# A change to a kernel

A Trainium2 kernel in raw Bass. Each change is traced through the code before it is run; then its result is given, and at the end why.

## The inputs

From the reference program:

~~~python
D_MODEL = 1024
BATCH = 1
SEQ = 512
DEPTH = 2
DEC_BATCH = 8
DEC_SEQ = 8
PAST_LEN = 256
PAGE_SIZE = 128
SSD_HEADS = 6
SSD_HEAD_DIM = 64
SSD_INNER = SSD_HEADS * SSD_HEAD_DIM
SSD_GROUPS = 2
SSD_STATE = 128
SSD_CONV = 4
SSD_CONV_DIM = SSD_INNER + 2 * SSD_GROUPS * SSD_STATE
SSD_CHUNK = 64
GLA_HEADS = 4
GLA_HEAD_K = 32
GLA_HEAD_V = 64
GLA_DK = GLA_HEADS * GLA_HEAD_K
GLA_DV = GLA_HEADS * GLA_HEAD_V
GLA_GATE_RANK = 16
GLA_TAU = 16.0
GLA_CHUNK = 16
ATT_HEADS = 6
ATT_HEAD_DIM = 64
ATT_DIM = ATT_HEADS * ATT_HEAD_DIM
DILATION_PATTERNS = ((128, 1), (512, 4), (2048, 16))
ATT_MAX_WINDOW = 2048
ATT_KEYS = DILATION_PATTERNS[0][0] // DILATION_PATTERNS[0][1] + 1
ATT_Q_BLOCK = 64
D_MIX = SSD_INNER + GLA_DV + ATT_DIM
IN_SPLITS = (SSD_INNER, SSD_CONV_DIM, SSD_HEADS,
             GLA_DK, GLA_DK, GLA_DV, GLA_DV, GLA_GATE_RANK,
             ATT_DIM, ATT_DIM, ATT_DIM)
D_IN_PROJ = sum(IN_SPLITS)
D_FF = ((8 * D_MODEL // 3 + 127) // 128) * 128
~~~

The reference program's inputs, by name, type and shape:

~~~text
x_prompt: float32 [1, 512, 1024]
x_sample: float32 [8, 8, 1024]
c_prompt: float32 [1, 1024]
c_sample: float32 [8, 1024]
state_ssd: float32 [2, 8, 6, 64, 128]
state_ssd_conv: float32 [2, 8, 3, 896]
state_gla: float32 [2, 8, 4, 32, 64]
cache_attn_k: float32 [2, 8, 256, 6, 64]
cache_attn_v: float32 [2, 8, 256, 6, 64]
w_in: float32 [2, 1024, 3222]
w_out: float32 [2, 1024, 1024]
ssd_conv_w: float32 [2, 4, 896]
ssd_conv_b: float32 [2, 896]
ssd_dt_bias: float32 [2, 6]
ssd_a_log: float32 [2, 6]
ssd_d: float32 [2, 6]
ssd_norm_w: float32 [2, 384]
gla_w_gate: float32 [2, 16, 128]
gla_b_gate: float32 [2, 128]
gla_norm_w: float32 [2, 64]
norm_w: float32 [2, 3, 1024]
w_mod: float32 [2, 1024, 9216]
b_mod: float32 [2, 9216]
ffn1_w_in: float32 [2, 1024, 5632]
ffn1_w_out: float32 [2, 2816, 1024]
ffn2_w_in: float32 [2, 1024, 5632]
ffn2_w_out: float32 [2, 2816, 1024]
norm_f: float32 [1024]
~~~

## The kernel

This version passes the check below. Parts that the changes do not touch are left out, as marked.

~~~python
import math
from contextlib import ExitStack
import concourse.bass as bass
from concourse import mybir
F32 = mybir.dt.float32
F32R = mybir.dt.float32r
I32 = mybir.dt.int32
ALU = mybir.AluOpType
ACT = mybir.ActivationFunctionType
AX = mybir.AxisListType
D = 1024
DEPTH = 2
SEQ = 512
NB, NI = 8, 8
TS = NB * NI
T = SEQ + TS
HALF = T // 2
P = 128
DT = D // P
NSEQ = 1 + NB
FF = ((8 * D // 3 + 127) // 128) * 128
FT = FF // P
PAST = 256
EPS = 1e-6
SH, SP_, SN, SG = 6, 64, 128, 2
# ... lines 26 to 34 left out
NJ = AH * AD // P
NCH = SEQ // P
NTT = NCH + 1
# ... lines 38 to 44 left out
HF = FT // 2
N_FFN = 2 * (HF + DT)
U_FFN1 = 0
U_IN = U_FFN1 + N_FFN
# ... lines 49 to 53 left out
U_OUT = U_IN + len(IN_UNITS)
U_FFN2 = U_OUT + DT // 2
U_END = U_FFN2 + N_FFN
MODC = 3
KH = DT // 2
QW = KH * P
XW = KH * HALF
NWQ = 7 * QW
# ... lines 62 to 77 left out
def groups_after(n):
    if n >= U_END:
        return groups_after(U_END - 1) + groups_after(n - U_END)
    if n < U_IN:
        return n + 1
    if n < U_OUT:
        return U_IN + sum(1 for g in GROUPS if g[0] <= n - U_IN)
    done = U_IN + len(GROUPS)
    if n < U_FFN2:
        return done + 2 * (n - U_OUT + 1)
    return done + DT + n - U_FFN2 + 1
def program(nc, A, O):
    ctx = ExitStack()
    with ctx:
        def sb(name, shape, dt=F32):
            return ctx.enter_context(nc.sbuf_tensor(name, shape, dt))
# ... lines 94 to 96 left out
        group_done = ctx.enter_context(nc.semaphore("group_done"))
        stage_ctx, stage_sems = ExitStack(), {}
        def sem(name):
            if name not in stage_sems:
                stage_sems[name] = stage_ctx.enter_context(nc.semaphore(name))
            return stage_sems[name]
# ... lines 103 to 146 left out
        def carve(tensor, sizes, start=0):
            out, at = [], start
# ... lines 149 to 158 left out
        def own(scope, name, shape, dt=F32):
            named[name] = named.get(name, -1) + 1
            return scope.enter_context(nc.sbuf_tensor(f"{name}_{named[name]}", shape, dt))
        def scoped(scope, name, sizes, dt=F32):
            return carve(own(scope, name, [P, sum(size(s) for s in sizes)], dt), sizes)
        def place(name, at, shape, dt=F32):
            with ExitStack() as scope:
                if at:
                    own(scope, "below", [P, at])
                return own(scope, name, shape, dt)
        X_BASE = 2 * HF * T + 2 * QW + 4 * HALF + 2 * NWQ
        sq = place("squares", 2 * HF * T + 2 * QW, [P, 2, T])
        u0 = [place(f"u0{n}", X_BASE + 3 * XW + i * SLOT, [P, SLOT], F32R) for i, n in enumerate("HL")]
        XL_BASE = X_BASE + 7 * XW + P
# ... lines 173 to 281 left out
        class Link:
            def __init__(self, e, name):
                self.e, self.s, self.n = e, sem(name), 0
            def __call__(self, ins):
                self.n += 1
                ins.then_inc(self.s, 1)
                self.e.wait_ge(self.s, self.n)
# ... lines 289 to 307 left out
        def finish_mods(e, link, norms, gate=None):
# ... lines 309 to 337 left out
        def inverse(e, h):
            return e.reciprocal(half(rms, h), half(rms, h))
        def next_hi(e, unit):
            n, high, _ = unit
            e.wait_ge(w_ready[n % 2], 32 * (n // 2 + 1))
            e.activation(high, wslot[:, n % 2, 0:high.shape[-1]], ACT.Copy).then_inc(w_hi, 1)
        def next_lo(e, unit):
            n, high, low = unit
            e.wait_ge(w_hi, n + 1)
            e.tensor_tensor(low, wslot[:, n % 2, 0:high.shape[-1]], high.bitcast(F32), ALU.subtract).then_inc(w_split, 1)
        def ffn_opening(n):
            return [(n, u0[0][:], u0[1][:]), (n + 1, u1[0][:], u1[1][:])]
        def in_opening(n):
            return [(n + m, slot_view(in_w[0], n + m), slot_view(in_w[1], n + m)) for m in range(2)]
        with ExitStack() as st:
# ... lines 353 to 383 left out
            def _(e):
# ... lines 385 to 395 left out
                link(e.affine_select(out=ident[:], in_=ident[:], compare_op=ALU.not_equal, fill=1.0,
                                     base=0, pattern=[[-1, P]], channel_multiplier=1))
                link(e.affine_select(out=tri[:], in_=ones[:], compare_op=ALU.is_ge, fill=0.0,
                                     base=0, pattern=[[1, P]], channel_multiplier=-1))
                link(e.affine_select(out=gts[:], in_=ones[:], compare_op=ALU.is_gt, fill=0.0,
                                     base=0, pattern=[[-1, P]], channel_multiplier=1))
                link(e.affine_select(out=bsel[:], in_=bsel[:], compare_op=ALU.is_ge, fill=0.0,
                                     base=0, pattern=[[-NI, NB]], channel_multiplier=1))
                link(e.affine_select(out=bsel[:], in_=bsel[:], compare_op=ALU.is_gt, fill=0.0,
                                     base=NI, pattern=[[NI, NB]], channel_multiplier=-1))
# ... lines 406 to 412 left out
            def _(e):
# ... lines 414 to 418 left out
                for lay in range(DEPTH):
                    rows, crow = prow[:, 2 * lay, :], prow[:, 2 * lay + 1, :]
# ... lines 421 to 590 left out
        def mod_col(m, d, s=0, n=1):
            return modT[:, bass.ds(m * DT + d, 1), s:s + n].rearrange("p a s -> p (a s)")
# ... lines 593 to 620 left out
        def second_inverse(e, q):
            e.wait_ge(sem(q + "root"), 1)
            inverse(e, 1).then_inc(sem(q + "inverse"), 1)
            e.wait_ge(sem(q + "inverse"), 1)
# ... lines 625 to 631 left out
        def prompt(h):
            return slice(h * HALF, min(SEQ, (h + 1) * HALF))
        def scale_x(e, k, d, h, out):
            return e.scalar_tensor_tensor(out=out, in0=xT[:, d, prompt(h)], scalar=modA[:, k, d, 0:1],
                                          in1=rms[:, prompt(h)], op0=ALU.mult, op1=ALU.mult)
        def shift_low(e, k, d, out, x, high):
            return e.scalar_tensor_tensor(out=out, in0=x, scalar=mod_col(3 * k, d), in1=high.bitcast(F32),
                                          op0=ALU.add, op1=ALU.subtract)
        def tail_sums(e, q):
# ... lines 641 to 654 stand in the diff
            square_half(e, DT - 1, 0).then_inc(sem(q + "sq_half"), 1)
            e.wait_ge(sem(q + "tail_sumsq"), 1)
            root(e, 0, 0).then_inc(sem(q + "tail_root"), 1)
# ... lines 658 to 666 stand in the diff
            e.wait_ge(sem(q + "sq_half"), 1)
            e.wait_ge(sem(q + "sq_added"), DT - 3)
            add_square_half(e, DT - 2, 0).then_inc(sem(q + "sq6_added"), 1)
            first_done(DT - 1)
            add_first(e, m, DT - 1, banks[1]).then_inc(sem(q + "x_half"), 1)
# ... lines 672 to 678 stand in the diff
            if opening:
                next_lo(e, opening[1])
            e.wait_ge(sem(q + "sq_half"), 3)
            add_square_half(e, DT - 2, 1)
        def x_parts(hH, hL, kt):
            v = [halves(h[:, kt * T:(kt + 1) * T]) for h in (hH, hL)]
            return [(v[0][:, j, :], v[1][:, j, :]) for j in range(2)]
        def opening_after(n0):
# ... lines 687 to 692 stand in the diff
        BANK_OF = {"P1": 0, "P6": 0, "P5": 0, "P3": 0, "P7": 1, "P4": 1, "P2": 2}
        X_AT = {"P2": 0, "P3": 1, "P1": 2, "P6": 3, "P7": 4, "P5": 5, "P4": 6}
        XB21, XB22, XB11, XT2, XT3, XT1, XT4 = range(7)
        def ffn_block(l, q, k, m_gate, n0, next_units, pending):
# ... lines 697 to 702 stand in the diff
                    nonlocal at
                    v = place(q + name, at, shape, dt)
                    at += size(shape[1:])
                    return v
                actH, actL = [region(n, [P, HF, T], F32R) for n in ("actH", "actL")]
                sums, snaps = region("sums", [P, 2 * QW])[:], region("snaps", [P, 4 * HALF])[:]
                wqH, wqL = [region(n, [P, NWQ], F32R) for n in ("wqH", "wqL")]
                xH = region("xH", [P, 7 * XW], F32R)
                at = XL_BASE
                xL = region("xL", [P, 7 * XW], F32R)
                at = T
                b12H, hf = region("b12H", [P, XW], F32R), region("hf", [P, DT, T])
                at += T
                b12L, tb = region("b12L", [P, XW], F32R), region("tb", [P, 4, XW])
# ... lines 717 to 720 left out
                sg = snaps[:, 2 * HALF:4 * HALF]
                T2, T3, T1, T4 = range(4)
# ... lines 723 to 728 stand in the diff
                    return b12[:, j * HALF:(j + 1) * HALF] if kt < KH else x_tile(x, XB22, j)
                def h_tile(x, b12, kt, h):
                    return x_tile(x, XB11 if kt < KH else XB21, kt % KH) if h == 0 else second_tile(x, b12, kt)
# ... lines 732 to 743 left out
                mod_t0, mod_l = (3 * DT, l) if first else (0, l + 1)
                early = 0 if pending else 2
# ... lines 746 to 766 left out
                def down_hi(e, n, i=0):
# ... lines 768 to 771 left out
                    else:
                        e.wait_ge(group_done, groups_after(n - 2) + 2 * i)
                    e.activation(down_w(wqH, n), w_raw(n)[:, 0:HF * P], ACT.Copy).then_inc(w_hi, 1)
# ... lines 775 to 778 left out
                with nc.Block(no_gpsimd_drain=True) as block:
                    @block.sync
                    def _(e):
                        def mod(half, k2, i):
                            m = 8 * half + k2 + 2 * i
                            if later(m + early):
                                e.wait_ge(mod_used, m + early)
# ... lines 786 to 792 left out
                        for half in range(2):
# ... lines 794 to 802 left out
                            if half == 0 and early:
# ... lines 804 to 812 left out
                            for k2 in range(2):
                                if b + k2 < next_units:
                                    down(half, k2, DT // 2 - 1, lambda: load_unit(e, b + k2))
                                else:
# ... lines 817 to 826 stand in the diff
                                    e.wait_ge(w_split, n0 + n + 1)
                                if n == 1:
                                    for side in range(2):
# ... lines 830 to 839 stand in the diff
                                    second_sums(e, q)
                        ins.then_inc(group_done, 1)
                        for side in range(2):
                            if side == 0:
# ... lines 844 to 847 left out
                            for kt in range(DT):
                                for h in range(2):
                                    ins = plain((wqH, wqL), side, kt, QW * 5 * side, h, 6 * side + h)
                            ins.then_inc(group_done if side else gate_done, 1)
                        def up(half, n, i):
                            g = tile_of(half, n, i)
                            u = g - PLAIN
                            opening = isinstance(g, int) and g == PLAIN
# ... lines 856 to 873 left out
                            for name in PRODUCTS:
# ... lines 875 to 877 left out
                                for j in range(KH):
                                    at = W_AT[name] * QW + j * P
# ... lines 880 to 882 left out
                                ins.then_inc(group_done if name == "P3" else prod, 1)
# ... lines 884 to 889 left out
                        def down(half, k2, i):
# ... lines 891 to 900 left out
                            for kt in range(HF):
                                if isinstance(i, int) and k2 + i == 0:
                                    e.wait_ge(act_ready, half * HF + kt + 1)
# ... lines 904 to 908 left out
                                if kt == HF - 1:
                                    ins.then_inc(group_done, 1)
# ... lines 911 to 916 left out
                        def last_down(d, h):
# ... lines 918 to 922 left out
                            for kt in range(HF):
# ... lines 924 to 928 left out
                                if kt == HF - 1:
                                    ins.then_inc(group_done if h else sem(q + "first_done"), 1)
# ... lines 931 to 940 left out
                        def mod_group(m):
                            e.wait_ge(wm_ready, 16 * (m + early) + 16)
                            mod_products(e, wm, 6, range(DT)).then_inc(mod_used, 1)
                        def turn(m):
                            e.wait_ge(mrow_ready, m + early + 1)
                            if later(m + early):
                                e.wait_ge(mods_kept, m + early)
# ... lines 948 to 967 left out
                    def _(e):
                        def hi_gate(n, i, free):
                            raw_ready(e, n, i)
                            free()
                            e.activation(wqH[:, 0:2 * QW], w_raw(n)[:, 0:2 * QW], ACT.Copy).then_inc(hi, 1)
                        def hi_rest(n, i, a=1):
                            e.wait_ge(group_done, groups_after(n - 1) + 2 * i)
                            e.activation(wqH[:, (3 + a) * QW:7 * QW], w_raw(n)[:, a * QW:4 * QW], ACT.Copy)\
                                .then_inc(w_hi, 1)
                        def hi_sums():
                            e.activation(wqH[:, 2 * QW:4 * QW], sums, ACT.Copy).then_inc(hi, 1)
# ... lines 979 to 982 left out
                        def copy(g, m, dst, bank, done):
# ... lines 984 to 986 left out
                            e.activation(dst, PS[:, bank, 0:HALF], ACT.Copy).then_inc(snap, 1)
                        def gate_b(half, n, i):
                            g = tile_of(half, n, i)
                            e.wait_ge(group_done, groups_after(n) + 2 * i)
                            e.wait_ge(fin, 2 * g)
                            e.activation(sgB, PS[:, unit_set(half, n), 0:HALF], ACT.Silu).then_inc(gate_ready, 1)
                        def unit(half, n, i, opening=False, middle=None, ending=None):
                            g = tile_of(half, n, i)
                            u, s = g - PLAIN, unit_set(half, n)
                            if not opening:
# ... lines 997 to 1000 left out
                            if not opening or half == 0:
                                high_act(g - 1, g - 1 - half * HF)
                            if middle is None:
# ... lines 1004 to 1008 left out
                            if middle is None:
                                e.wait_ge(s_ready, 4 * u + 7)
                                hi_sums()
# ... lines 1012 to 1038 stand in the diff
                        high(0, 1)
                        high_samples()
                        high(1, 1)
                        for d in range(2, DT):
                            high(d, 1)
                            whole(d - 2, 1)
                        whole(DT - 2, 1)
                        whole(DT - 1, 1)
                        e.preload_act_table(ACT.Silu)
                        def high_t(m):
                            e.wait_ge(sem(q + "t_ops"), (2, 3, 1, 4)[m])
                            e.activation(x_type(xH, XT2 + m), tb[:, m, :], ACT.Copy).then_inc(sem(q + "t_high"), 1)
                        def plain_gate(g, bank):
                            e.wait_ge(group_done, groups_after(n0 + g))
                            if g:
                                e.wait_ge(fin, 2 * g)
                            e.activation(halves(sg), PS[:, bank:bank + 2, 0:HALF], ACT.Silu).then_inc(gate_ready, 2)
# ... lines 1056 to 1065 left out
                        e.wait_ge(group_done, groups_after(n0 + 2))
# ... lines 1067 to 1075 left out
                        def keep_rows(m):
                            e.wait_ge(mod_used, m + early + 1)
                            if later(m + early):
                                e.wait_ge(mods_turned, m + early)
                            keep_mod_rows(e, mrow, 6).then_inc(mrow_ready, 1)
                        for half in range(2):
# ... lines 1082 to 1094 left out
                            if half == 0:
# ... lines 1096 to 1101 left out
                                mods(half, 1, DT // 2 - 1, lambda: hi_gate(
                                    b, 0, lambda: e.wait_ge(group_done, groups_after(b - 2))))
                                e.wait_ge(s_ready, 4 * (HF - PLAIN) + 3)
                                e.wait_ge(group_done, groups_after(b - 1))
# ... lines 1106 to 1114 left out
                    def _(e):
# ... lines 1116 to 1119 left out
                        def lo_rest(n, i, count, a=1):
                            e.wait_ge(w_hi, n + 1 + 2 * i)
                            e.wait_ge(lo, count)
                            e.tensor_tensor(wqL[:, (3 + a) * QW:7 * QW], w_raw(n)[:, a * QW:4 * QW],
                                            wqH[:, (3 + a) * QW:7 * QW].bitcast(F32), ALU.subtract).then_inc(w_split, 1)
# ... lines 1125 to 1130 left out
                        def weight_sums(half, n, i):
# ... lines 1132 to 1137 left out
                            e.tensor_tensor(sums[:, QW:2 * QW], a11, a21, ALU.subtract).then_inc(s_ready, 1)
# ... lines 1139 to 1141 left out
                            e.tensor_tensor(sums[:, 0:QW], a21, a11, ALU.subtract).then_inc(s_ready, 1)
                        def last_sum(half, n, i):
# ... lines 1144 to 1147 left out
                            e.tensor_tensor(a12, a12, sums[:, 0:QW], ALU.subtract).then_inc(s_ready, 1)
                        def combine(out, bank, m, g, done, s_done):
# ... lines 1150 to 1152 left out
                            e.tensor_tensor(out, PS[:, bank, 0:HALF], out, ALU.add).then_inc(comb, 1)
# ... lines 1154 to 1162 left out
                        def plain_act(g, bank):
# ... lines 1164 to 1166 left out
                            e.tensor_tensor(halves(ft), PS[:, bank:bank + 2, 0:HALF], halves(sg), ALU.mult).then_inc(fin, 2)
# ... lines 1168 to 1172 left out
                        def unit(half, n, i, opening=False, middle=None):
# ... lines 1174 to 1180 left out
                            if not opening or half == 0:
                                low_act(g - 1, g - 1 - half * HF)
                            if middle is None:
# ... lines 1184 to 1189 left out
                            if middle is None:
# ... lines 1191 to 1193 left out
                        link = Link(e, q + "norm_step")
                        s3 = hf[:, :, SEQ:T]
                        s4 = s3.rearrange("p d (b i) -> p d b i", i=NI)
# ... lines 1197 to 1203 stand in the diff
                        def low_samples():
                            e.wait_ge(sem(q + "h_hi_samples"), 2)
                            for m in range(2):
# ... lines 1207 to 1217 stand in the diff
                            next_lo(e, opening_units[1])
                        sample_scale(e, link, k, s4)
                        if pending:
                            second_inverse(e, q)
                        else:
                            link(inverse(e, 1))
                        scaled(0, 1)
                        sample_rms(e, link, s3)
                        sample_shift(e, k, s4).then_inc(sem(q + "h_sample"), 1)
                        scaled(1, 1)
                        low_samples()
                        low(0, 1)
                        for d in range(2, DT):
                            scaled(d, 1)
                            low(d - 1, 1)
                        low(DT - 1, 1)
                        lo_gate(n0 + 2, 0, 1)
                        e.wait_ge(w_hi, n0 + 3)
                        e.tensor_tensor(wqL[:, 5 * QW:7 * QW], w_raw(n0 + 2)[:, 2 * QW:4 * QW],
                                        wqH[:, 5 * QW:7 * QW].bitcast(F32), ALU.subtract).then_inc(w_split, 1)
# ... lines 1238 to 1243 left out
                        def low_t(m):
                            e.wait_ge(sem(q + "t_high"), (T2, T3, T1, T4).index(m) + 1)
# ... lines 1246 to 1258 left out
                        e.wait_ge(group_done, groups_after(n0 + 1))
# ... lines 1260 to 1269 left out
                        def add(half, k2, i):
                            n = down_units(half)[0] + k2
                            e.wait_ge(group_done, groups_after(n) + 2 * i)
# ... lines 1273 to 1281 left out
                        def bias(t):
# ... lines 1283 to 1293 left out
                        def keep(m):
                            e.wait_ge(mods_turned, m + early + 1)
                            keep_mods(e, mod_t0 + m * MODC, bias(m * MODC)).then_inc(mods_kept, 1)
                        for half in range(2):
# ... lines 1298 to 1308 left out
                            if half == 0:
                                for k2 in range(2):
                                    mods(half, k2, 0, lambda: down_lo(e, a + 1 + k2))
                                    if k2 == 0 and early:
                                        e.wait_ge(mods_kept, early)
# ... lines 1314 to 1321 left out
                                def ahead():
# ... lines 1323 to 1338 left out
                            tail_dve(e, q, m_gate, (2, 4), lambda d: e.wait_ge(sem(q + "first_done"), d - DT + 3),
# ... lines 1340 to 1351 left out
        for l in range(DEPTH):
            u_ffn1, u_in, u_out, u_ffn2, u_end = [l * U_END + n for n in (U_FFN1, U_IN, U_OUT, U_FFN2, U_END)]
# ... lines 1354 to 1407 left out
            NU = AH * NCH
# ... lines 1409 to 1414 left out
            X, qx, qE = carve(att_t, [(2, T), (2, T), (1, T)])
# ... lines 1416 to 1427 left out
            def first(v, k):
# ... lines 1429 to 1453 left out
            with nc.Block(no_gpsimd_drain=True) as block:
# ... lines 1455 to 1498 left out
                def _(e):
                    def group(n, part=0, parts=1):
# ... lines 1501 to 1511 left out
                        for kt in range(part * DT // parts, (part + 1) * DT // parts):
# ... lines 1513 to 1516 left out
                            else:
                                at = kt * T + c * P
# ... lines 1519 to 1672 left out
                            e.wait_ge(sem(q + "h_ready"), lows(kt, h))
# ... lines 1674 to 1774 left out
                def _(e):
                    def high(d, h):
                        e.wait_ge(sem(q + "t_ready"), DT * h + d + 1)
                        e.activation(tile_of_h(hH, d, h), ring(d, h), ACT.Identity, bias=mod_col(3, d))\
                            .then_inc(sem(q + "h_hi"), 1)
# ... lines 1780 to 1903 left out
                def _(e):
# ... lines 1905 to 1909 left out
                            e.wait_ge(sem(q + "h_ready"), lows((d - 4) % DT, h if d >= 4 else 0))
                        scale_x(e, 1, d, h, ring(d, h)).then_inc(sem(q + "t_ready"), 1)
                    def low(d, h):
                        e.wait_ge(sem(q + "h_hi"), DT * h + d + 1)
                        shift_low(e, 1, d, tile_of_h(hL, d, h), ring(d, h), tile_of_h(hH, d, h))\
                            .then_inc(sem(q + "h_ready"), 1)
# ... lines 1916 to 1930 left out
                        .then_inc(sem(q + "h_ready"), 1)
# ... lines 1932 to 2052 left out
                    def scaled(n):
                        k, w = LEVELS[n], lev_width(n)
                        x, k_, q_ = X[:, n % 2, 0:w], kx[:, n % 2, 0:w], qx[:, n % 2, 0:w]
                        e.wait_ge(sem("lev_exp"), n)
                        if n >= 3:
                            e.wait_ge(sem("lev_scored"), n - 1)
                        if n == 1:
                            e.tensor_tensor(k_, gkT[:, 0:w], x, ALU.mult).then_inc(sem("lev_qk"), 1)
                            return
                        e.tensor_tensor(second(q_, k), second(gqT[:, 0:w], k), second(x, k), ALU.mult)\
                            .then_inc(sem("lev_qk"), 1)
                        if n == 2:
                            e.tensor_tensor(k_, gkT[:, 0:w], x, ALU.mult).then_inc(sem("lev_qk"), 1)
                            return
                        e.tensor_tensor(first(k_, k), first(gkT[:, 0:w], k), first(x, k), ALU.mult)\
                            .then_inc(sem("lev_qk"), 1)
# ... lines 2069 to 2187 left out
            ring, qbd, KT, Sd, PTd, ktok, rows = scoped(
# ... lines 2189 to 2193 left out
            rows, xdE, xdEs = rows[:, 0, :], xdE[:, 0, :], xdEs[:, 0, :]
            def key_rows(t):
                return ktok[:, t, :] if t < 2 else h0n[:, t - 2].rearrange("p j n -> p (j n)")
            nmaxd, rsumd = small[:, 2 * NU:2 * NU + NJ], small[:, 2 * NU + NJ:2 * NU + 2 * NJ]
# ... lines 2198 to 2207 left out
            V_ORDER = [b for k in sorted(VALUES_AT) for b in VALUES_AT[k]]
            PNEW = 4 * P
            def masked_p(j, m, s):
                at = (2 * m + s) * P
# ... lines 2212 to 2222 left out
            with nc.Block(no_gpsimd_drain=True) as block:
# ... lines 2224 to 2272 left out
                def _(e):
# ... lines 2274 to 2343 left out
                    def old_state_out(p, b):
                        e.wait_ge(sem("h0T_kept"), b + 1)
                        for h in range(SH):
                            j, h2 = divmod(h, 2)
                            at = j * TS + b * NI
# ... lines 2349 to 2421 left out
                    def values(bs):
                        first = V_ORDER.index(bs[0])
# ... lines 2424 to 2506 left out
                    def part(d, kts):
# ... lines 2508 to 2510 left out
                        for kt in kts:
                            if d == 0:
                                e.wait_ge(sem("mix_parts"), ORDER.index(kt) + 1)
# ... lines 2514 to 2516 left out
                        if kts[-1] == ORDER[-1]:
                            ins.then_inc(group_done, 1)
# ... lines 2519 to 2539 left out
                    def last_part(d, h):
# ... lines 2541 to 2551 left out
                        ins.then_inc(group_done if h else sem("out_first_done"), 1)
# ... lines 2553 to 2556 left out
                def _(e):
# ... lines 2558 to 2590 left out
                    def y_root():
                        e.wait_ge(sem("y_sumsq"), 1)
                        e.activation(y_inv, PS[:, 7, 0:HALF], ACT.Sqrt, scale=float(SG) / SI, bias=epsc[:])\
                            .then_inc(sem("y_rooted"), 1)
                    e.preload_act_table(ACT.Exp)
                    for k in range(NKB + 2):
                        p, g = divmod(k, 2)
                        exps(k)
                        if k == 0:
                            e.wait_ge(sem("rows_turned"), 1)
                            e.activation(rows[0:NTAIL, 0:512], PS[0:NTAIL, 2, :], ACT.Copy).then_inc(sem("rows_kept"), 1)
                            e.activation(rows[0:NTAIL, 512:CT * P], PS[0:NTAIL, 3, 0:CT * P - 512], ACT.Copy)\
                                .then_inc(sem("rows_kept"), 1)
                        for b in KEYS_AT[k] if k < NKB else ():
                            keep_keys(b)
                        if g == 1 and p >= 1:
# ... lines 2607 to 2613 stand in the diff
                    for j in range(NJ):
                        e.wait_ge(sem("dec_pt_turned"), j + 1)
                        for m in range(2):
# ... lines 2617 to 2627 left out
                    out_hi(e, u_out)
# ... lines 2629 to 2652 left out
                    out_hi(e, u_out + 1)
# ... lines 2654 to 2661 left out
                    for n in range(u_out + 2, u_ffn2):
                        out_hi(e, n)
                        for d in range(2 * (n - u_out) - 4, 2 * (n - u_out) - 2):
                            if d >= 0:
# ... lines 2666 to 2674 stand in the diff
                    def heads(x):
                        return x.rearrange("p (h q) -> p h q", q=SP_)
                    def steps(p):
# ... lines 2678 to 2701 left out
                    def parts(k):
# ... lines 2703 to 2714 left out
                        if c < NCH:
                            at = (p % 2) * SH + g * R3
# ... lines 2717 to 2725 left out
                    def decayed(p):
# ... lines 2727 to 2730 left out
                        else:
                            e.wait_ge(sem("y_done"), ORD.index(c - 1) + 1)
# ... lines 2733 to 2742 left out
                    def gated(p):
                        s, n = tok(ORD[p])
                        e.wait_ge(sem("y_done"), p + 1)
                        at = (p % 2) * NJ
# ... lines 2747 to 2751 left out
                        e.tensor_tensor(zT[:, :, s], yb[:, at:at + NJ, 0:n], zT[:, :, s], ALU.mult).then_inc(sem("y_gated"), 1)
# ... lines 2753 to 2769 left out
                    for h2 in range(2):
                        for m in range(2):
                            r = slice(h2 * AD, (h2 + 1) * AD)
                            dst = qbd[r, :, m, :].rearrange("p j (g q i) -> p j g q i", q=4, i=NI)[:, :, :, 2 * m + h2, :]
                            src = aqT[r, :, SEQ:T].rearrange("p j (g q i) -> p j g q i", q=2, i=NI)[:, :, :, m, :]
                            e.tensor_copy(dst, src).then_inc(sem("qbd_ready"), 1)
# ... lines 2776 to 2804 left out
                    for a, z, src in ((0, PAST, dec_scores), (PAST, PAST + TS, new_scores)):
                        e.scalar_tensor_tensor(out=Sd[:, :, a:z], in0=src.rearrange("p (j s) -> p j s", j=NJ),
                                               scalar=-scale, in1=bc(ndec[:, a:z], 1, NJ), op0=ALU.mult, op1=ALU.add)\
                            .then_inc(sem("dec_neg"), 1)
# ... lines 2809 to 2815 stand in the diff
                    times_dt(4)
                    causal(7)
# ... lines 2818 to 2824 left out
                    out_lo(e, u_out)
# ... lines 2826 to 2829 left out
                    for j in range(NJ):
                        e.tensor_scalar(Sd[:, j, 0:P], PS[:, 1, j * P:(j + 1) * P], rsumd[:, j:j + 1], None, ALU.mult)\
# ... lines 2832 to 2838 left out
                    for n, kt in enumerate(READY):
                        e.wait_ge(sem("mix_hi"), n + 1)
                        e.wait_ge(sem("dec_o_turned"), 1)
                        e.tensor_tensor(mix_tile(1, kt), mix[:, kt, :], mix_tile(0, kt).bitcast(F32), ALU.subtract)\
# ... lines 2843 to 2849 stand in the diff
                    for t, g, a, z in ((0, 0, 0, P), (1, 0, 0, 64), (1, 1, 64, P), (2, 1, 0, P)):
                        e.wait_ge(sem("y_spread_kept"), 2 * g + 2)
# ... lines 2852 to 2855 left out
                    for n, kt in enumerate(ORDER[len(READY):]):
# ... lines 2857 to 2859 left out
                    for d in range(DT - 2):
                        e.wait_ge(group_done, groups_after(u_out - 1) + d + 1)
                        add_to_x(e, link, 5, d, out_bank(d), d % 2).then_inc(sem("mix_added"), 1)
                        if d % 2 == 1 and d // 2 + 2 < DT // 2:
# ... lines 2864 to 2872 stand in the diff
            mixer.close()
            end_stage()
            ffn_block(l, "f2_", 2, 8, u_ffn2, u_end + 2 if l + 1 < DEPTH else u_end, (5, 3))
            end_stage()
        with ExitStack() as st:
            hf, yt = scoped(st, "final", [(DT, T), (NTT, D)])
            with nc.Block() as block:
                q = "out_"
# ... lines 2881 to 2889 left out
                def _(e):
                    second_sums(e, q)
                    for t in range(NTT):
# ... lines 2893 to 2896 left out
                        for c in range(2):
                            for d in range(4):
                                if t in (0, 2):
                                    e.wait_ge(sem(q + "h_ready"), DT * (t // 2) + 4 * c + d + 1)
# ... lines 2901 to 2904 left out
                def _(e):
                    def scaled(h):
                        for d in range(DT):
                            e.scalar_tensor_tensor(out=half(hf[:, d, :], h), in0=half(xT[:, d, :], h),
                                                   scalar=normf[:, d:d + 1], in1=half(rms, h),
                                                   op0=ALU.mult, op1=ALU.mult).then_inc(sem(q + "h_ready"), 1)
# ... lines 2911 to 2950 left out
    arrays, ins, outs = {}, {}, {}
# ... lines 2952 to 2954 left out
        ins[name] = nc.dram_tensor(f"in_{name}", a.shape, _mybir.dt.from_np(a.dtype), kind="ExternalInput").ap()
# ... lines 2956 to 2960 left out
~~~

## The check

Each version is built for the chip and then run in the instruction-level simulator with its race detector on. The run must end, and the outputs must be finite and agree with the reference within bounds. A version can fail by a data race, a semaphore race, a deadlock, NaN or inf, wrong values, a read of memory that it has not written, or a refusal by the build. The simulator fills memory that was never written with NaN and refuses most reads of bytes that still belong to an earlier tile. The race detector takes semaphore waits and drains, with what follows from them, as order. Queue order serves between TensorE's matmuls and transposes, except in the row-tile case below; on another engine it does not order a compute instruction's write after an earlier compute instruction's read, whatever the distance. It also counts as data races, when nothing orders them, two engines on one PSUM bank and 32-partition quadrant, reads included; two matmuls from different row tiles of one tiling mode into one bank and quadrant; and two Pool instructions in which different Q7 cores both read or both write the same 16 partitions, the cores being counted from each operand's start partition. A wait on an engine's compute instruction covers its earlier compute instructions. Most reads of SBUF or PSUM bytes last written under another tensor's name are refused, padding included.

## Change 1, to the kernel above

~~~diff
--- before.py
+++ after.py
@@ -641,14 +641,12 @@
             e.wait_ge(sem(q + "sq6_added"), 1)
             e.wait_ge(sem(q + "sq_half"), 2)
             sum_squares(e, 0, 0).then_inc(sem(q + "tail_sumsq"), 1)
-        def tail_act(e, q, opening, rows=lambda: None, early=False):
+        def tail_act(e, q, opening, rows=lambda: None, ahead=None):
             e.preload_act_table(ACT.Sqrt)
-            if opening and early:
-                next_hi(e, opening[0])
             e.wait_ge(sem(q + "x_half"), 1)
             e.wait_ge(sem(q + "sq_added"), DT - 4)
             square_half(e, DT - 2, 0).then_inc(sem(q + "sq_half"), 1)
-            if opening and not early:
+            if opening:
                 next_hi(e, opening[0])
             e.wait_ge(sem(q + "x_half"), 2)
             e.wait_ge(sem(q + "sq_added"), DT - 3)
@@ -658,9 +656,14 @@
             if opening:
                 next_hi(e, opening[1])
             rows()
+            if ahead is not None:
+                for i, d in enumerate(AHEAD):
+                    e.wait_ge(sem(q + "ahead"), i + 2)
+                    e.activation(ahead_x[0][:, i, :], ahead_t[:, i, :], ACT.Identity, bias=mod_col(3 * ahead, d))\
+                        .then_inc(sem(q + "ahead_hi"), 1)
             e.wait_ge(sem(q + "x_half"), 3)
             square_half(e, DT - 2, 1).then_inc(sem(q + "sq_half"), 1)
-        def tail_dve(e, q, m, banks, first_done, second_done, opening, before=lambda: None):
+        def tail_dve(e, q, m, banks, first_done, second_done, opening, before=lambda: None, ahead=None):
             first_done(DT - 2)
             add_first(e, m, DT - 2, banks[0]).then_inc(sem(q + "x_half"), 1)
             before()
@@ -672,7 +675,16 @@
             if opening:
                 next_lo(e, opening[0])
             e.wait_ge(sem(q + "tail_root"), 1)
-            inverse(e, 0)
+            if ahead is None:
+                inverse(e, 0)
+            else:
+                inverse(e, 0).then_inc(sem(q + "ahead"), 1)
+                e.wait_ge(sem(q + "ahead"), 1)
+                for i, d in enumerate(AHEAD):
+                    scale_x(e, ahead, d, 0, ahead_t[:, i, :]).then_inc(sem(q + "ahead"), 1)
+                for i, d in enumerate(AHEAD):
+                    e.wait_ge(sem(q + "ahead_hi"), i + 1)
+                    shift_low(e, ahead, d, ahead_x[1][:, i, :], ahead_t[:, i, :], ahead_x[0][:, i, :])
             second_done(DT - 2)
             link = Link(e, q + "tail_step")
             add_second(e, link, m, DT - 2, banks[0] + 1, small[:, 0:TS]).then_inc(sem(q + "x_half"), 1)
@@ -687,6 +699,11 @@
             if n0 % U_END == U_FFN1:
                 return in_opening(n0 - U_FFN1 + U_IN)
             return ffn_opening(n0 - U_FFN2 + U_END) if n0 // U_END + 1 < DEPTH else None
+        AHEAD = (2, 3)
+        XB11_AT = 2 * XW + AHEAD[0] * HALF
+        ahead_t = place("ahead_t", 2 * HF * T, [P, len(AHEAD), HALF])
+        ahead_x = [place(f"ahead_{n}", base + XB11_AT, [P, len(AHEAD), HALF], F32R)
+                   for n, base in (("H", X_BASE), ("L", XL_BASE))]
         PLAIN = 3
         PRODUCTS = ("P1", "P2", "P6", "P7", "P5", "P4", "P3")
         W_AT = {"P1": 0, "P2": 1, "P6": 2, "P7": 3, "P3": 4, "P5": 5, "P4": 6}
@@ -697,6 +714,10 @@
             opening_units = ffn_opening(n0)
             first = n0 % U_END == U_FFN1
             next_opening = opening_after(n0)
+            made = () if first else AHEAD
+            rest = [d for d in range(DT) if d not in made]
+            def opened(d, h):
+                return rest.index(d) + 1 if h == 0 else len(rest) + d + 1
             if True:
                 at = 0
                 def region(name, shape, dt=F32):
@@ -723,6 +744,8 @@
                 def x_type(x, t):
                     return x[:, t * XW:(t + 1) * XW]
                 def x_tile(x, t, j):
+                    if t == XB11 and j in made:
+                        return ahead_x[0 if x is xH else 1][:, made.index(j), :]
                     return x_type(x, t)[:, j * HALF:(j + 1) * HALF]
                 def second_tile(x, b12, kt):
                     j = kt % KH
@@ -817,10 +840,10 @@
                                     down(half, k2, DT // 2 - 1, lambda: None)
                     @block.tensor
                     def _(e):
-                        def plain(w, side, kt, at, h, bank):
+                        def plain(w, side, kt, at, h, bank, order=range(DT)):
                             w = [v[:, at + kt * P:at + (kt + 1) * P] for v in w]
                             return products(e, [PS[:, bank, 0:HALF]], w, [(h_tile(xH, b12H, kt, h), h_tile(xL, b12L, kt, h))],
-                                            kt == 0, kt == DT - 1)
+                                            kt == order[0], kt == order[-1])
                         for h in range(2):
                             for n, w in enumerate((u0, u1)):
                                 if h == 0:
@@ -830,10 +853,12 @@
                                         for kt in range(DT):
                                             ins = plain(w, side, kt, 2 * QW * side, h, 2 + 2 * side + h)
                                     continue
-                                for kt in range(DT):
-                                    e.wait_ge(sem(q + "h_ready"), kt + 1 if h == 0 else DT + 2 + kt + 1)
+                                order = [*made, *rest] if h == 0 else range(DT)
+                                for kt in order:
+                                    if h or kt not in made:
+                                        e.wait_ge(sem(q + "h_ready"), opened(kt, h) + 2 * h)
                                     for side in range(2):
-                                        ins = plain(w, side, kt, 2 * QW * side, h, 6 * side + h)
+                                        ins = plain(w, side, kt, 2 * QW * side, h, 6 * side + h, order)
                                 if h == 1:
                                     ins.then_inc(group_done, 1)
                                 elif pending:
@@ -1012,27 +1037,31 @@
                             e.wait_ge(comb, 3 * u + 1)
                             e.activation(s1, s1, ACT.Silu).then_inc(gate_ready, 1)
                         def high(d, h):
-                            e.wait_ge(sem(q + "t_ready"), DT * h + d + 1)
+                            e.wait_ge(sem(q + "t_ready"), opened(d, h))
                             e.activation(h_tile(xH, b12H, d, h)[:, 0:prompt(h).stop - prompt(h).start], hf[:, d, prompt(h)],
                                          ACT.Identity, bias=mod_col(3 * k, d)).then_inc(sem(q + "h_hi"), 1)
                         def whole(d, h):
-                            e.wait_ge(sem(q + "h_ready"), (DT + 2) * h + d + 1)
-                            e.activation(hf[:, d, prompt(h)], hf[:, d, prompt(h)], ACT.Identity, bias=mod_col(3 * k, d))\
+                            src = hf[:, d, prompt(h)]
+                            if h == 0 and d in made:
+                                src = ahead_t[:, made.index(d), :]
+                            else:
+                                e.wait_ge(sem(q + "h_ready"), opened(d, h) + 2 * h)
+                            e.activation(hf[:, d, prompt(h)], src, ACT.Identity, bias=mod_col(3 * k, d))\
                                 .then_inc(sem(q + "h_whole"), 1)
                         def high_samples():
                             e.wait_ge(sem(q + "h_sample"), 1)
                             for m in range(2):
                                 e.activation(sample_tiles(xH, b12H, m), hf[:, m * KH:(m + 1) * KH, SEQ:T], ACT.Copy)\
                                     .then_inc(sem(q + "h_hi_samples"), 1)
-                        high(0, 0)
-                        high(1, 0)
-                        for d in range(2, DT):
-                            high(d, 0)
-                            whole(d - 2, 0)
+                        high(rest[0], 0)
+                        high(rest[1], 0)
+                        for m in range(2, len(rest)):
+                            high(rest[m], 0)
+                            whole(rest[m - 2], 0)
                         if pending:
                             second_root(e, q)
-                        whole(DT - 2, 0)
-                        whole(DT - 1, 0)
+                        for d in (*rest[-2:], *made):
+                            whole(d, 0)
                         hi_gate(n0 + 2, 0, lambda: None)
                         e.wait_ge(w_ready[n0 % 2], 32 * (n0 // 2 + 2))
                         e.activation(wqH[:, 5 * QW:7 * QW], w_raw(n0 + 2)[:, 2 * QW:4 * QW], ACT.Copy).then_inc(w_hi, 1)
@@ -1197,7 +1226,7 @@
                         def scaled(d, h):
                             scale_x(e, k, d, h, hf[:, d, prompt(h)]).then_inc(sem(q + "t_ready"), 1)
                         def low(d, h):
-                            e.wait_ge(sem(q + "h_hi"), DT * h + d + 1)
+                            e.wait_ge(sem(q + "h_hi"), opened(d, h))
                             out, high = [h_tile(x, b, d, h)[:, 0:prompt(h).stop - prompt(h).start]
                                          for x, b in ((xL, b12L), (xH, b12H))]
                             shift_low(e, k, d, out, hf[:, d, prompt(h)], high).then_inc(sem(q + "h_ready"), 1)
@@ -1207,11 +1236,11 @@
                                 e.tensor_tensor(sample_tiles(xL, b12L, m), hf[:, m * KH:(m + 1) * KH, SEQ:T],
                                                 sample_tiles(xH, b12H, m).bitcast(F32), ALU.subtract)\
                                     .then_inc(sem(q + "h_ready"), 1)
-                        scaled(0, 0)
-                        for d in range(1, DT):
-                            scaled(d, 0)
-                            low(d - 1, 0)
-                        low(DT - 1, 0)
+                        scaled(rest[0], 0)
+                        for m in range(1, len(rest)):
+                            scaled(rest[m], 0)
+                            low(rest[m - 1], 0)
+                        low(rest[-1], 0)
                         if pending:
                             finish_x(e, q, pending, small[:, 0:TS])
                         else:
@@ -2607,7 +2636,7 @@
                             squares(p - 1)
                     exps(6)
                     for j in range(NJ):
-                        e.wait_ge(sem("dec_neg_max"), 1)
+                        e.wait_ge(sem("dec_neg"), 3)
                         e.activation(Sd[:, j, :], Sd[:, j, :], ACT.Exp, scale=-1.0, bias=nmaxd[:, j:j + 1],
                                      accum_out=rsumd[:, j:j + 1]).then_inc(sem("dec_exps"), 1)
                     e.wait_ge(sem("dec_zeroed"), 3)
@@ -2666,9 +2695,10 @@
                                 e.wait_ge(sem("mix_added"), d + 1)
                                 square(e, "out_", d)
                     for d in range(DT - 4, DT - 2):
+                        next_hi(e, ffn_opening(u_ffn2)[d - DT + 4])
                         e.wait_ge(sem("mix_added"), d + 1)
                         square(e, "out_", d)
-                    tail_act(e, "out_", ffn_opening(u_ffn2), early=True)
+                    tail_act(e, "out_", None, ahead=2)
                 @block.vector
                 def _(e):
                     link = Link(e, "dec_step")
@@ -2809,7 +2839,7 @@
                     parts(5)
                     causal(6)
                     e.wait_ge(sem("dec_neg"), 2)
-                    e.tensor_reduce(nmaxd, Sd[:], AX.X, ALU.min).then_inc(sem("dec_neg_max"), 1)
+                    e.tensor_reduce(nmaxd, Sd[:], AX.X, ALU.min).then_inc(sem("dec_neg"), 1)
                     after_outputs(2)
                     parts(6)
                     steps(4)
@@ -2843,7 +2873,6 @@
                             .then_inc(sem("mix_parts"), 1)
                     for b in range(NB // 2, NB):
                         new_state(b)
-                    link = Link(e, "mix_gated")
                     e.wait_ge(sem("y_rooted"), 1)
                     e.reciprocal(y_inv, y_inv).then_inc(sem("y_normed"), 1)
                     out_lo(e, u_out + 1)
@@ -2864,9 +2893,11 @@
                             out_lo(e, u_out + d // 2 + 2)
                         if d >= 2:
                             add_square(e, "out_", d - 1)
+                        if d >= DT - 4:
+                            next_lo(e, ffn_opening(u_ffn2)[d - DT + 4])
                     add_square(e, "out_", DT - 3)
                     tail_dve(e, "out_", 5, (out_bank(DT - 2), out_bank(DT - 1)), lambda d: e.wait_ge(sem("out_first_done"), d - DT + 3),
-                             lambda d: e.wait_ge(group_done, groups_after(u_out - 1) + d + 1), ffn_opening(u_ffn2))
+                             lambda d: e.wait_ge(group_done, groups_after(u_out - 1) + d + 1), None, ahead=2)
             scope.close()
             att_in.close()
             gla_in.close()
~~~

### Trace

1. The hunks in order.
- `tail_act`: `early` is replaced by `ahead`. It adds two ScalarE writes of `ahead_x[0]` from `ahead_t`, with semaphores `q+"ahead"` and `q+"ahead_hi"`.
- `tail_dve`: `inverse(e, 0)` increments `ahead`, then two `scale_x` write `ahead_t` and two `shift_low` write `ahead_x[1]`.
- New placements: `AHEAD = (2, 3)`, `ahead_t`, `ahead_H`, `ahead_L`.
- `ffn_block`: `made`, `rest`, `opened`. `x_tile` redirects XB11 tiles 2 and 3.
- `plain` takes `order`, with start and stop flags on banks `6*side+h`. The `h_ready` waits are renumbered.
- ScalarE `high` and `whole`, and VectorE `low` and `scaled`, loop over `rest`.
- `dec_neg_max` is merged into `dec_neg`.
- The mixer tail moves `next_hi` and `next_lo` of `ffn_opening(u_ffn2)` into its loops.
- `link = Link(e, "mix_gated")` is removed, so `dec_step` stays in use.
- The tail calls pass `None, ahead=2`.

2. Numbers. T=576, HALF=288, FF=2816, FT=22, HF=11, KH=4, QW=512, XW=1152, NWQ=3584.
- X_BASE = 12672+1024+1152+7168 = 22016.
- XL_BASE = 22016+8064+128 = 30208.
- XB11_AT = 2304+576 = 2880.
- In elements: `ahead_t` covers 12672..13248, `ahead_H` 24896..25472, `ahead_L` 33088..33664.
- `sq` starts at 13696 and `u0H` at X_BASE+3456 = 25472, so `ahead_H` ends exactly where `u0H` begins.
- In the FFN, `ahead_t` lies over `sums` (12672..13696). `hf` spans 1728..6336 and `tb` 8064..12672, both clear of it.

3. Mixer tail handshake, q="out_".
- VectorE: the inverse makes `ahead`=1 and waits for 1, then `scale_x` for d=2 and d=3 makes 2 and 3.
- ScalarE waits for `i + 2`, that is 2 and then 3, and increments `ahead_hi` to 1 and 2. `shift_low` waits for 1 and 2.
- Can these cycle? ScalarE reaches the ahead loop after `root(...).then_inc(tail_root)`, which VectorE waits for before the inverse. ScalarE's `x_half` 3 wait comes after the loop, and VectorE produces that count after `shift_low`. No cycle forms.
- `xT` tiles 2 and 3 were written by `add_to_x` earlier on VectorE. The self-wait on `ahead` 1 covers those writes, since a wait on a compute instruction covers the engine's earlier compute instructions.
- `prompt(0)` is 0..288, matching `[P, 2, HALF]`. `shift_low` has SBUF inputs that all start at partition 0.
- The `shift_low` writes carry no increment. They are read only after the block end and `end_stage()`, as the bare `inverse(e, 0)` was before.

4. What occupied the ahead bytes in the mixer?
- `ahead_H` and `ahead_L` are the first writes into 24896..25472 and 33088..33664 during the mixer tail.
- VectorE has passed `first_done(DT - 1)` before these writes, which orders them after the TensorE first-half products of the last tile. The second-half products of `last_part(d, 1)` may still be running, since `second_done` comes after `shift_low`.
- Whether their operands (`mix_tile`, out weights) overlap these ranges is fixed in lines left out.

5. FFN2 counts. made=(2,3), rest=[0,1,4,5,6,7].
- `opened(d,0)` gives 1..6 and `opened(d,1)` gives 7+d.
- `t_ready`: six `scaled(.,0)` calls, then `scaled(0,1)` makes 7 and the last makes 14, equal to opened(7,1).
- `h_hi` runs the same way.
- `h_ready`: six lows, `low_samples` adds 2 to reach 8, `low(0,1)` makes 9 = 7+2, and the last makes 16 = 14+2.
- For FFN1, rest is all eight tiles and opened(d,1)+2 = d+11 = DT+2+d+1, the old value.

6. TensorE order for h=0 is [2,3,0,1,4,5,6,7]. The start flag falls on kt=2 and the stop flag on kt=7. Banks 0 and 6 each hold one group, so the first matmul issued clears the bits. For h=1 `order` is `range(DT)`. The third plain unit keeps the default order and reads `ahead_x` through `x_tile` under the name that wrote it.

7. Does anything read tiles 2 and 3 of XB11 under the name `xH` or `xL`?
- `x_tile` is redirected, but `x_type(x, XB11)` is not.
- P1 has `X_AT` 2, which equals XB11. Its operand in `up` is in lines 875 to 882, left out beyond `at = W_AT[name] * QW + j * P`.
- If that line goes through `x_tile(x, X_AT[name], j)`, then `t == XB11` matches and the read is under the ahead name. The redirect sits in `x_tile` and not in `h_tile`, which fits that use. The printed lines show no whole-type read of XB11: `high_t` writes types XT2+m = 3..6 only.

8. `h_whole` order.
- ScalarE now runs `whole` for 0,1,4,5, then 6,7, then 2,3. The total after h=0 is still 8, and after h=1 it is 16.
- A consumer that waits per tile index would be met too early for tiles 2 and 3. The `tb` operations that consume it are issued in lines 1246 to 1258, left out. They work on whole XW types (`tb[:, m, :]`) and follow `low(DT - 1, 1)`.
- The self-covering also helps. `low(0,1)` waits for `h_hi` 7, the increment of `high(0, 1)`, which ScalarE issues after `whole(3, 0)`. All later VectorE work is therefore ordered after every h=0 `whole`, whatever count is used.

9. Is `ahead_t` overwritten before `whole(2,0)` and `whole(3,0)` read it?
- The printed writers of `sums` are VectorE's `weight_sums`, called after the h=1 lows, so the `h_hi` wait of step 8 orders them.
- The write of `hf[:, 2:4, prompt(0)]` has no earlier access in the block, and `s3` touches columns 512..576 only.

10. `dec_neg`. The two `scalar_tensor_tensor` calls make 1 and 2, VectorE waits for 2, and the reduce makes 3. ScalarE waits for 3. All increments come from one engine in order.

11. The removed link. `link` stays the `dec_step` object, whose `n` keeps counting, so each wait equals its own increment. No wait is lost, and one semaphore is freed. Together with step 10, that offsets the two new semaphores.

12. Moved `next_hi` and `next_lo`.
- ScalarE order: `out_hi` up to unit u_ffn2-1, `next_hi(u_ffn2)` before square 4, `next_hi(u_ffn2+1)` before square 5. The `w_hi` counts stay n+1.
- VectorE's last `out_lo` is at d=3, then `next_lo` at d=4 and d=5, so `w_split` stays in order.
- Cycle test: the VectorE d=4 trip needs `add_square(3)` and `w_hi` from `next_hi(0)`. ScalarE issues that after square 3 (`mix_added` 4, made at d=3). At d=5 VectorE needs square 4, which needs `mix_added` 5, already made, and then `next_hi(1)`. That needs the load into slot 1, which is free after the d=3 `out_lo`. The load's own waits are left out.
- Is the destination free? `u0H` was written at nearly this point before (`early=True`, after square 5), now two squares sooner. `u0L` and `u1` move from the tail to d=4 and d=5, while TensorE still works on tiles 5 to 7. `next_hi` waits only on `w_ready`. The placement of `u1` and of the mixer's out weights is left out.

13. Weighing. Every printed count agrees, no cycle closes, and the names match on the printed reads. The remaining exposure is in unprinted layout: the earlier `u0` and `u1` writes against mixer operands (a race), and an `x_type` read of XB11 (a refused read). The riskiest new access visible is ScalarE's read of `ahead_t` over `sums`, closed by `e.wait_ge(sem(q + "h_hi"), opened(d, h))` in `low(0, 1)`. The forecast is a pass.

Verdict before the run: it passes the check (chance of passing: 66 in 100).

### Result

The version passed the check. It also gave the right result on a Trainium2 chip.

## Why change 1 passed

A near version read memory that it had not written, or went out of bounds:

~~~text
RuntimeError: Attempt to read data for sbuf tensor f2_xH_0 (id: 111) accessed memory that's potentially conflicting with
  - ahead_H_0 (line 161, 
~~~

From that version to this one:

~~~diff
--- before.py
+++ after.py
@@ -745,4 +745,6 @@
                     return x[:, t * XW:(t + 1) * XW]
                 def x_tile(x, t, j):
+                    if t == XB11 and j in made:
+                        return ahead_x[0 if x is xH else 1][:, made.index(j), :]
                     return x_type(x, t)[:, j * HALF:(j + 1) * HALF]
                 def second_tile(x, b12, kt):
~~~

The weakest place was the tensor name under which FFN2 reads tiles 2 and 3 of XB11. The mixer tail writes them as `ahead_H` and `ahead_L`, placed at `base + XB11_AT`. For H that is 22016 + 2880 = 24896, the same bytes as `x_type(xH, XB11)[:, 2*HALF:4*HALF]`, since `xH` starts at X_BASE and 2·1152 + 2·288 = 2880. In FFN2 `high` and `low` run over `rest` for h=0, so they do not write those bytes under `f2_xH` or `f2_xL`.

The rule comes from the check: most reads of bytes last written under another tensor's name are refused. The line that satisfies it is `if t == XB11 and j in made: return ahead_x[0 if x is xH else 1][:, made.index(j), :]`.

Without it, `h_tile` falls through to `x_type(x, t)[...]`. The message names that pair of tensors, a read of `f2_xH_0` conflicting with `ahead_H_0`. The reading instruction is not named. It is likely the first `plain` matmul, because `order = [*made, *rest]` starts at kt=2. Before the change `high` wrote all eight tiles through `h_tile`, so writer and reader shared one name.

The addresses coincide and a block end separates write and read, so the near version would likely read the right bytes on a chip (not run).

The trace in hindsight. Steps 6 and 7 decided it: they asked under which name tiles 2 and 3 of XB11 are read and closed on the `x_tile` redirect, the lines the near version lacks. Step 7 looked mainly at P1 in `up`, whereas the first read that needs the redirect is likely `plain` at kt=2.

Steps 4, 7, 8 and 12 rested partly on left-out lines. Step 12's "at nearly this point before" leaned on earlier behaviour, not on a wait. The pass settles these for the check: no refused read of XB11, no reported race of the ahead, `u0` or `u1` writes with mixer operands, and no deadlock over the slot 1 load.

To carry over. When part of a stage's input is computed early in the previous block into a new tensor placed over the same bytes, list every later reader of those bytes. Check that each goes through the tensor name that wrote them, starting with the first matmul of the new order.
